# A change to a kernel

A Trainium2 kernel in Tile for eight cores. Each change is traced through the code before it is run; then its result is given, and at the end why.

## The inputs

From the reference program:

~~~python
D_MODEL = 2048
BATCH = 1
SEQ = 512
DEPTH = 1
D_MIX = D_MODEL
WIDTH_A = D_MIX // 2
WIDTH_B = D_MIX - WIDTH_A
CHUNK = 128
HEADS_A = 8
DH_A = WIDTH_A // HEADS_A
HEADS_B = 16
DH_B = WIDTH_B // HEADS_B
Q_BLOCK = 128
EPS = 1e-6
SPLIT_SIZES = (WIDTH_A, WIDTH_A, WIDTH_A, WIDTH_B, WIDTH_B, WIDTH_B, WIDTH_B, HEADS_B)
D_IN = sum(SPLIT_SIZES)
kernel_name = "hybrid_gmlp_forgetting_attn_block"
_drawn_inputs = setup_float32
def setup_float32(seed: int = 0) -> dict:
    key = jax.random.key(0)
    ks = jax.random.split(key, 16)
    f32 = jnp.float32
    nrm = lambda k, shape: jax.random.normal(k, shape, dtype=f32)
    row_scale = (1.0 / jnp.sqrt(jnp.arange(1, CHUNK + 1, dtype=f32)))[None, None, :, None]
    b_f = jnp.linspace(1.0, 5.0, HEADS_B, dtype=f32)[None, :] + 0.1 * nrm(ks[11], (DEPTH, HEADS_B))
    return {
        "x": nrm(ks[0], (BATCH, SEQ, D_MODEL)),
        "c": nrm(ks[1], (BATCH, D_MODEL)),
        "norm_g": 1.0 + 0.1 * nrm(ks[2], (DEPTH, D_MODEL)),
        "w_ada": nrm(ks[3], (DEPTH, D_MODEL, 3 * D_MODEL)) * D_MODEL ** -0.5,
        "b_ada": 0.01 * nrm(ks[4], (DEPTH, 3 * D_MODEL)),
        "w_in": nrm(ks[5], (DEPTH, D_MODEL, D_IN)) * D_MODEL ** -0.5,
        "ln_v_g": 1.0 + 0.1 * nrm(ks[6], (DEPTH, WIDTH_A)),
        "ln_v_b": 0.01 * nrm(ks[7], (DEPTH, WIDTH_A)),
        "w_s": nrm(ks[8], (DEPTH, HEADS_A, CHUNK, CHUNK)) * row_scale,
        "b_s": 1.0 + 0.1 * nrm(ks[9], (DEPTH, HEADS_A, CHUNK)),
        "b_f": b_f,
        "w_out": nrm(ks[10], (DEPTH, D_MIX, D_MODEL)) * D_MIX ** -0.5,
        "final_g": 1.0 + 0.1 * nrm(ks[12], (D_MODEL,)),
    }
def setup_float32(seed=0):
    import zlib
    import numpy as np
    out = dict(_drawn_inputs(seed))
    spreads = {}
    factors = {'b_ada': 4.974, 'ln_v_b': 8.0}
    for name, (base, spread) in spreads.items():
        noise = np.random.default_rng([zlib.crc32(name.encode()), seed]).standard_normal(out[name].shape)
        drawn = base * np.exp(spread * noise) if base else spread * noise
        out[name] = __import__('jax').numpy.asarray(drawn.astype(out[name].dtype))
    for name, factor in factors.items():
        out[name] = (out[name] * factor).astype(out[name].dtype)
    return out
def setup_inputs():
    return {k: jnp.asarray(v).astype(jnp.bfloat16) for k, v in setup_float32(0).items()}
~~~

## The kernel

This version passes the check below.

~~~python
from contextlib import ExitStack
from concourse import mybir
import concourse.bass as bass
bf = mybir.dt.bfloat16
f32 = mybir.dt.float32
i32 = mybir.dt.int32
ACT = mybir.ActivationFunctionType
ALU = mybir.AluOpType
AX = mybir.AxisListType
ET = mybir.EngineType
PS = bass.MemoryType.PSUM
EPS = 1e-6
NEG = -1.0e30
def input_shard_spec():
    r = ("core_a", "core_b", "hbm")
    return {
        "c": (None, r),
        "w_ada": (None, r, None),
        "ln_v_g": (None, r),
        "ln_v_b": (None, r),
        "w_s": (None, r, None, None),
        "b_s": (None, r, None),
        "b_f": (None, r),
        "w_out": (None, None, r),
        "final_g": (r,),
    }
def kernel(tc, ins, outs):
    nc = tc.nc
    x, c, w_ada, b_ada, w_in = ins["x"], ins["c"], ins["w_ada"], ins["b_ada"], ins["w_in"]
    out = outs[0]
    V, S, T, G, D = nc.vector, nc.scalar, nc.tensor, nc.gpsimd, nc.sync
    dep = lambda a, b: tc.add_manual_dep(
        a.ins, b.ins.name, mybir.DependencyInfo(mybir.DependencyClass.Sync, mybir.DependencyReason.DATA), reason="order")
    with ExitStack() as es:
        sb = es.enter_context(tc.tile_pool(name="sb", bufs=1))
        rot = es.enter_context(tc.tile_pool(name="rot", bufs=2))
        rot3 = es.enter_context(tc.tile_pool(name="rot3", bufs=4))
        pz = es.enter_context(tc.tile_pool(name="pz", bufs=4, space=PS))
        pq = es.enter_context(tc.tile_pool(name="pq", bufs=2, space=PS))
        pt = es.enter_context(tc.tile_pool(name="pt", bufs=1, space=PS))
        pm = es.enter_context(tc.tile_pool(name="pm", bufs=1, space=PS))
        def t(shape, dt, name):
            return sb.tile(shape, dt, name=name)
        modr = [t([128, 9, 16], f32, f"modr{s}") for s in range(2)]
        xq = [t([128, 4, 8, 64], bf, f"xq{q}") for q in range(4)]
        str_ = t([128, 8, 8], f32, "statr")
        gr = t([128, 8, 2], f32, "gater")
        yr = [t([128, 8, 2, 128], bf, f"yr{i}") for i in range(4)]
        fr = [t([128, 8, 129], f32, f"fr{i}") for i in range(4)]
        ident = t([128, 128], bf, "ident")
        G.memset(ident[:], 0.0)
        G.affine_select(out=ident[:], in_=ident[:], compare_op=ALU.not_equal, fill=1.0, base=0,
                        pattern=[[-1, 128]], channel_multiplier=1)
        eps = t([128, 1], f32, "eps")
        G.memset(eps[:], EPS)
        ones = t([128, 128], f32, "ones")
        G.memset(ones[:], 1.0)
        triu = t([128, 128], f32, "triu")
        G.affine_select(out=triu[:], in_=ones[:], compare_op=ALU.is_ge, fill=0.0, base=0,
                        pattern=[[1, 128]], channel_multiplier=-1)
        mneg = t([128, 128], bf, "mneg")
        G.memset(mneg[:], 0.0)
        G.affine_select(out=mneg[:], in_=mneg[:], compare_op=ALU.is_ge, fill=NEG, base=0,
                        pattern=[[-1, 128]], channel_multiplier=1)
        idf = t([128, 128], f32, "idf")
        G.tensor_copy(out=idf[:], in_=ident[:])
        qka = t([128, 4, 2, 2, 68], bf, "qka")
        qa, ka = qka[:, :, 0], qka[:, :, 1]
        G.memset(qa, 8.0)
        scr = t([128, 4], f32, "scr")
        dummy = t([128, 512], bf, "dummy")
        G.memset(dummy[:], 0.0)
        es.enter_context(nc.allow_low_precision(reason="bf16 data path"))
        cc = es.enter_context(tc.collective(
            replica_groups=[list(range(8))],
            shared_outs=[*[b[:, 0:8] for b in modr]] + [b[:] for b in (*xq, str_, gr, *yr, *fr)], sems=16))
        sems = list(cc.sems)
        def bcast(o, i, **kw):
            s = sems.pop(0)
            n = cc.remote_dma_broadcast_einops(o, i, remote_sem=s, **kw)
            trig = cc.last_trigger
            cc.wait_inc(s, n, acquire=[o])
            return trig
        es.enter_context(tc.manual_schedule(engines={ET.PE, ET.Activation, ET.DVE, ET.SP}))
        chain = []
        def load(o, i, gate=4):
            d = D.dma_start(out=o, in_=i)
            if len(chain) >= gate:
                dep(d, chain[-gate])
            chain.append(d)
            return d
        pid = D.partition_id()
        xown = t([64, 2048], bf, "xown")
        D.dma_start(out=xown[:], in_=x[0, bass.ds(pid * 64, 64), :])
        cc2 = t([128, 2], bf, "cc2")
        pack = t([64, 128], bf, "pack")
        wada = [t([128, 2, 2, 1024], bf, f"wada{s}") for s in range(2)]
        wadg = t([128, 2, 2048], bf, "wadg")
        ada_src = w_ada[0, :, 0:4096].rearrange("(k p) (g h c) -> p h k g c", p=128, g=2, h=2)
        S.dma_start(out=wada[0][:, 0, 0], in_=ada_src[:, 0, 0, 0])
        S.dma_start(out=cc2[:], in_=c[0, :].rearrange("(k p) -> p k", p=128))
        S.dma_start(out=wada[0][:, 0, 1], in_=ada_src[:, 0, 0, 1])
        S.activation(out=scr[:, 0:1], in_=eps[:], func=ACT.Gelu)
        load(wada[0][:, 1], ada_src[:, 0, 1])
        D.dma_start(out=pack[0:48, :], in_=b_ada[0, :].rearrange("(k p) -> k p", p=128))
        D.dma_start(out=pack[48:64, :], in_=ins["norm_g"][0, :].rearrange("(k p) -> k p", p=128))
        bsT = t([128, 1], bf, "bsT")
        lng = t([128, 128], bf, "lng")
        lnb = t([128, 128], bf, "lnb")
        bfb = t([128, 2], bf, "bfb")
        wsn = t([128, 128], bf, "wsn")
        fgb = t([128, 256], bf, "fgb")
        w1 = t([128, 16, 386], bf, "w1")
        w2 = t([128, 16, 512], bf, "w2")
        wsrc = w_in[0, :, 0:7168].rearrange("(k p) (g c) -> p k g c", p=128, c=1024)[:, :, :, bass.ds(pid * 128, 128)]
        fsrc = w_in[0, :, bass.ds(pid * 2 + 7168, 2)].rearrange("(k p) c -> p k c", p=128)
        def ld1(k, n):
            for i, g in enumerate((1, 3, 4)):
                load(w1[:, k:k + n, i * 128:(i + 1) * 128], wsrc[:, k:k + n, g])
        def ld2(k, n):
            for i, g in enumerate((0, 2, 5, 6)):
                load(w2[:, k:k + n, i * 128:(i + 1) * 128], wsrc[:, k:k + n, g])
        load(w1[:, :, 384:386], fsrc)
        ld1(0, 4)
        la = load(wada[1][:, 0], ada_src[:, 1, 0])
        load(wada[1][:, 1], ada_src[:, 1, 1])
        D.dma_start(out=bfb[:], in_=ins["b_f"][0, :].unsqueeze(0).to_broadcast([128, 2]))
        ld1(4, 4)
        lb = chain[-3]
        ld1(8, 4)
        ld1(12, 4)
        nw2 = len(chain)
        ld2(0, 4)
        D.dma_start(out=wsn[:], in_=ins["w_s"][0, 0])
        D.dma_start(out=bsT[:], in_=ins["b_s"][0, 0, :].unsqueeze(1))
        ld2(4, 4)
        ld2(8, 4)
        load(wadg[:], w_ada[0, :, 4096:6144].rearrange("(k p) c -> p k c", p=128))
        ld2(12, 4)
        bgb = t([128, 256], bf, "bgb")
        wo = t([128, 16, 256], bf, "wo")
        xs = t([128, 4, 256], bf, "xs")
        D.dma_start(out=bgb[:], in_=b_ada[0, bass.ds(pid * 256 + 4096, 256)].unsqueeze(0).to_broadcast([128, 256]))
        D.dma_start(out=lng[:], in_=ins["ln_v_g"][0, :].unsqueeze(0).to_broadcast([128, 128]))
        D.dma_start(out=lnb[:], in_=ins["ln_v_b"][0, :].unsqueeze(0).to_broadcast([128, 128]))
        load(wo[:, 0:8], ins["w_out"][0, 0:1024].rearrange("(k p) c -> p k c", p=128))
        load(wo[:, 8:16], ins["w_out"][0, 1024:2048].rearrange("(k p) c -> p k c", p=128))
        load(xs[:], x[0, :, bass.ds(pid * 256, 256)].rearrange("(n p) c -> p n c", p=128))
        D.dma_start(out=fgb[:], in_=ins["final_g"][:].unsqueeze(0).to_broadcast([128, 256]))
        th = t([128, 2], f32, "th")
        ch = t([128, 2], f32, "ch")
        cO = t([128, 2], bf, "cO")
        S.activation(out=th[:], in_=cc2[:], func=ACT.Tanh, scale=0.5)
        V.tensor_scalar(out=ch[:], in0=cc2[:], scalar1=0.5, scalar2=None, op0=ALU.mult)
        V.scalar_tensor_tensor(out=cO[:], in0=th[:], scalar=1.0, in1=ch[:], op0=ALU.add, op1=ALU.mult)
        S.activation(out=scr[:, 1:2], in_=eps[:], func=ACT.Sqrt)
        xn = t([64, 2048], bf, "xn")
        sq = xn
        ssum = t([64, 2], f32, "ssum")
        rst = t([64, 1], f32, "rst")
        h0 = 1088
        S.activation(out=sq[:, 0:h0], in_=xown[:, 0:h0], func=ACT.Square, accum_out=ssum[:, 0:1])
        V.scalar_tensor_tensor(out=sq[:, h0:2048], in0=xown[:, h0:2048], scalar=1.0, in1=xown[:, h0:2048],
                               op0=ALU.mult, op1=ALU.mult, accum_out=ssum[:, 1:2])
        V.tensor_scalar(out=ssum[:, 1:2], in0=ssum[:, 1:2], scalar1=1.0 / 2048, scalar2=EPS, op0=ALU.mult, op1=ALU.add)
        S.activation(out=rst[:], in_=ssum[:, 0:1], func=ACT.Sqrt, scale=1.0 / 2048, bias=ssum[:, 1:2])
        V.reciprocal(out=rst[:], in_=rst[:])
        packT = t([128, 64], f32, "packT")
        ps = pt.tile([128, 64], bf, name="t")
        T.transpose(out=ps[:], in_=pack[:], identity=ident[0:64, 0:64])
        S.copy(out=packT[:], in_=ps[:])
        xnT = t([128, 16, 64], bf, "xnT")
        def own(q):
            V.tensor_scalar(out=xn[:, q * 512:(q + 1) * 512], in0=xown[:, q * 512:(q + 1) * 512],
                            scalar1=rst[:], scalar2=None, op0=ALU.mult)
            pp = pq.tile([128, 4, 64], bf, name="q")
            for k in range(4):
                T.transpose(out=pp[:, k, :], in_=xn[:, (q * 4 + k) * 128:(q * 4 + k + 1) * 128],
                            identity=ident[0:64, 0:64])
            return pp
        def own2(q, pp):
            tt = V.tensor_tensor(out=xnT[:, q * 4:(q + 1) * 4, :], in0=pp[:],
                            in1=packT[:, 48 + q * 4:52 + q * 4].unsqueeze(2).to_broadcast([128, 4, 64]), op=ALU.mult)
            return tt, bcast(xq[q][:], xnT[:, q * 4:(q + 1) * 4, :], repeat="R p k t -> S p k R t")
        hT = t([128, 16, 512], bf, "hT")
        asc = t([128, 2, 16], f32, "asc")
        for s in range(2):
            G.tensor_copy(out=modr[s][:, 8, 0:8], in_=packT[:, s * 8:8 + s * 8])
            G.tensor_scalar(out=modr[s][:, 8, 8:16], in0=packT[:, 16 + s * 8:24 + s * 8], scalar1=1.0, scalar2=None,
                            op0=ALU.add)
        def gemv(s):
            gp = pt.tile([128, 16], f32, name="t")
            for g in range(2):
                for j in range(8):
                    col = g * 8 + j
                    for kk in range(2):
                        T.matmul(out=gp[:, col:col + 1], lhsT=wada[s][:, kk, g, j * 128:(j + 1) * 128],
                                 rhs=cO[:, kk:kk + 1], start=(kk == 0), stop=(kk == 1))
            ms = t([128, 16], f32, f"ms{s}")
            cp = S.copy(out=ms[:], in_=gp[:])
            bcast(modr[s][:, 0:8], ms[:], repeat="R p f -> S p R f")
            return cp
        def coef(s):
            V.tensor_reduce(out=asc[:, s], in_=modr[s][:].rearrange("p r f -> p f r"), axis=AX.X, op=ALU.add)
        def make_h(k):
            V.tensor_scalar(out=hT[:, k, :], in0=xq[k // 4][:, k % 4].rearrange("p r t -> p (r t)"),
                            scalar1=asc[:, k // 8, 8 + k % 8:9 + k % 8], scalar2=asc[:, k // 8, k % 8:k % 8 + 1], op0=ALU.mult, op1=ALU.add)
        def warm(n):
            wz = pt.tile([128, 512], f32, name="t")
            for _ in range(n):
                T.matmul(out=wz[:], lhsT=ident[:], rhs=dummy[:], start=True, stop=True)
        gemv(0)
        p0 = own(0)
        dep(la, own2(0, p0)[0])
        p1_ = own(1)
        own2(1, p1_)
        p2_ = own(2)
        dep(own2(2, p2_)[1], la)
        p3_ = own(3)
        dep(own2(3, p3_)[1], lb)
        warm(3)
        coef(0)
        for k in range(8):
            make_h(k)
        z1 = [pz.tile([128, 512], f32, name="z") for _ in range(4)]
        def p1(k, n):
            T.matmul(out=z1[n][:, 0:386], lhsT=hT[:, k, n * 128:(n + 1) * 128], rhs=w1[:, k, :],
                     start=(k == 0), stop=(k == 15))
        for k in range(4):
            for n in range(4):
                p1(k, n)
        gemv(1)
        warm(6)
        for k in range(4, 8):
            for n in range(4):
                p1(k, n)
        coef(1)
        for k in range(8, 16):
            make_h(k)
        for k in range(8, 12):
            for n in range(4):
                p1(k, n)
        wsT = t([128, 128], bf, "wsT")
        ps = pt.tile([128, 128], bf, name="t")
        T.transpose(out=ps[:], in_=wsn[:], identity=ident[:])
        V.tensor_copy(out=wsT[:], in_=ps[:])
        G.affine_select(out=wsT[:], in_=wsT[:], compare_op=ALU.is_ge, fill=0.0, base=0,
                        pattern=[[1, 128]], channel_multiplier=-1)
        va = t([128, 4, 128], f32, "va")
        vb = t([128, 4, 128], bf, "vb")
        st = t([128, 8], f32, "st")
        vsq = t([128, 128], bf, "vsq")
        fz = t([128, 4, 2], f32, "fz")
        S.activation(out=scr[:, 0:1], in_=eps[:], func=ACT.Gelu)
        for n in range(4):
            for k in range(12, 16):
                p1(k, n)
            V.tensor_tensor(out=fz[:, n], in0=z1[n][:, 384:386], in1=bfb[:], op=ALU.add)
            S.activation(out=va[:, n], in_=z1[n][:, 0:128], func=ACT.Gelu, accum_out=st[:, n:n + 1])
            V.tensor_copy(out=qka[:, n, :, :, 0:64],
                          in_=z1[n][:, 128:384].rearrange("p (g h d) -> p g h d", g=2, h=2))
            S.activation(out=vsq[:], in_=va[:, n], func=ACT.Square, accum_out=st[:, 4 + n:5 + n])
        bcast(str_[:], st[:], repeat="R p f -> S p R f")
        z2 = {}
        def p2(k, n):
            if n not in z2:
                z2[n] = pz.tile([128, 512], f32, name="z")
            T.matmul(out=z2[n][:], lhsT=hT[:, k, n * 128:(n + 1) * 128], rhs=w2[:, k, :],
                     start=(k == 0), stop=(k == 15))
        def pair(*ks):
            for k in ks:
                p2(k, 0)
                p2(k, 1)
        fa = t([128, 8], f32, "fa")
        S.activation(out=fa[:], in_=fz[:].rearrange("p n h -> p (n h)"), func=ACT.Softplus, scale=-1.0)
        S.activation(out=scr[:, 1:2], in_=eps[:], func=ACT.Exp)
        qT = t([67, 2, 512], bf, "qT")
        kT = t([67, 2, 512], bf, "kT")
        def tr(src, h):
            ps = pt.tile([128, 512], bf, name="t")
            for n in range(4):
                T.transpose(out=ps[0:67, n * 128:(n + 1) * 128], in_=src[:, n, h, 0:67], identity=ident[:])
            if src is qa:
                V.tensor_scalar(out=qT[:, h, :], in0=ps[0:67, :], scalar1=0.125, scalar2=None, op0=ALU.mult)
            else:
                (S.copy if h else V.tensor_copy)(out=kT[:, h, :], in_=ps[0:67, :])
        pair(0, 1, 2)
        tr(qa, 0)
        pair(3)
        tr(qa, 1)
        Fp = pm.tile([128, 512], f32, name="m")
        T.matmul(out=Fp[:, 0:8], lhsT=triu[:], rhs=fa[:], start=True, stop=False, skip_group_check=True)
        for m in range(3):
            T.matmul(out=Fp[:, 2 * m + 2:8], lhsT=ones[:],
                     rhs=fa[:, 2 * m:2 * m + 2].unsqueeze(1).to_broadcast([128, 3 - m, 2]),
                     start=False, stop=(m == 2), skip_group_check=True)
        nF = t([128, 4, 2], f32, "nF")
        Fv = Fp[:, 0:8].rearrange("p (n h) -> p n h", h=2)
        V.tensor_copy(out=ka[:, :, :, 64], in_=Fv)
        V.tensor_tensor(out=nF[:], in0=Fv, in1=ka[:, :, :, 64], op=ALU.subtract)
        V.tensor_copy(out=ka[:, :, :, 65], in_=nF[:])
        V.tensor_tensor(out=ka[:, :, :, 66], in0=nF[:], in1=ka[:, :, :, 65], op=ALU.subtract)
        pair(4)
        tr(ka, 0)
        pair(5)
        tr(ka, 1)
        PT = {}
        rs = {}
        Pt = {}
        sbk = [pq.tile([128, 512], f32, name="q"), pq.tile([128, 512], f32, name="q")]
        def score(i):
            n, h = units[i]
            L = (n + 1) * 128
            sp = sbk[i % 4]
            T.matmul(out=sp[:, 0:L], lhsT=qT[:, h, n * 128:L], rhs=kT[:, h, 0:L], start=True, stop=False,
                     skip_group_check=True)
            T.matmul(out=sp[:, n * 128:L], lhsT=ident[:], rhs=mneg[:], start=False, stop=True,
                     skip_group_check=True)
            nm = t([128, 1], f32, f"nm{n}{h}")
            V.tensor_reduce(out=nm[:], in_=sp[:, 0:L], axis=AX.X, op=ALU.max, negate=True)
            P = Pt[n, h] = rot3.tile([128, 512], bf, name="P")
            r = rs[n, h] = t([128, 1], f32, f"rs{n}{h}")
            S.activation(out=P[:, 0:L], in_=sp[:, 0:L], func=ACT.Exp, bias=nm[:], accum_out=r[:])
        def ptr(i):
            n, h = units[i]
            L = (n + 1) * 128
            P, r = Pt[n, h], rs[n, h]
            ptp = (pm if i % 2 else pt).tile([128, 512], bf, name="m" if i % 2 else "t")
            for m in range(n + 1):
                T.transpose(out=ptp[:, m * 128:(m + 1) * 128], in_=P[:, m * 128:(m + 1) * 128], identity=ident[:])
            p = PT[n, h] = t([128, 512], bf, f"PT{n}{h}")
            (S.copy if h else V.tensor_copy)(out=p[:, 0:L], in_=ptp[:, 0:L])
            V.reciprocal(out=r[:], in_=r[:])
        units = [(n, h) for n in (3, 2, 1, 0) for h in range(2)]
        sr = t([128, 8], f32, "sr")
        mu = t([128, 4], f32, "mu")
        var = t([128, 4], f32, "var")
        rv = t([128, 4], f32, "rv")
        hv = t([128, 4], f32, "hv")
        wv = t([128, 4], f32, "wv")
        vl = t([128, 4, 128], bf, "vl")
        def ln_a():
            V.tensor_reduce(out=sr[:], in_=str_[:].rearrange("p r f -> p f r"), axis=AX.X, op=ALU.add)
            G.tensor_scalar(out=mu[:], in0=sr[:, 0:4], scalar1=1.0 / 1024, scalar2=None, op0=ALU.mult)
            G.tensor_tensor(out=var[:], in0=mu[:], in1=mu[:], op=ALU.mult)
            G.tensor_scalar(out=hv[:], in0=sr[:, 4:8], scalar1=1.0 / 1024, scalar2=None, op0=ALU.mult)
            G.tensor_tensor(out=var[:], in0=hv[:], in1=var[:], op=ALU.subtract)
            G.tensor_scalar(out=var[:], in0=var[:], scalar1=0.0, scalar2=EPS, op0=ALU.max, op1=ALU.add)
        def ln_b():
            V.tensor_scalar(out=rv[:].bitcast(i32), in0=var[:].bitcast(i32), scalar1=1, scalar2=None,
                            op0=ALU.arith_shift_right)
            V.tensor_scalar(out=rv[:].bitcast(i32), in0=rv[:].bitcast(i32), scalar1=-1, scalar2=0x5F3759DF,
                            op0=ALU.mult, op1=ALU.add)
            G.tensor_scalar(out=hv[:], in0=var[:], scalar1=-0.5, scalar2=None, op0=ALU.mult)
            for _ in range(3):
                G.tensor_tensor(out=wv[:], in0=rv[:], in1=rv[:], op=ALU.mult)
                G.tensor_tensor(out=wv[:], in0=wv[:], in1=hv[:], op=ALU.mult)
                G.tensor_scalar(out=wv[:], in0=wv[:], scalar1=1.5, scalar2=None, op0=ALU.add)
                G.tensor_tensor(out=rv[:], in0=rv[:], in1=wv[:], op=ALU.mult)
        def ln_c(n):
            V.scalar_tensor_tensor(out=va[:, n], in0=va[:, n], scalar=mu[:, n:n + 1], in1=lng[:],
                                   op0=ALU.subtract, op1=ALU.mult)
            V.scalar_tensor_tensor(out=vl[:, n], in0=va[:, n], scalar=rv[:, n:n + 1], in1=lnb[:],
                                   op0=ALU.mult, op1=ALU.add)
        pair(6)
        sbk += [pz.tile([128, 512], f32, name="z"), pz.tile([128, 512], f32, name="z")]
        score(0)
        score(1)
        pair(7)
        score(2)
        ln_a()
        pair(8)
        score(3)
        ptr(0)
        pair(9)
        ln_b()
        score(4)
        ptr(1)
        pair(10)
        score(5)
        ptr(2)
        gp = pm.tile([128, 16], f32, name="m")
        for j in range(16):
            for kk in range(2):
                T.matmul(out=gp[:, j:j + 1], lhsT=wadg[:, kk, j * 128:(j + 1) * 128],
                         rhs=cO[:, kk:kk + 1], start=(kk == 0), stop=(kk == 1))
        gms = t([128, 16], f32, "gms")
        V.tensor_copy(out=gms[:], in_=gp[:])
        bcast(gr[:], gms[:], rearrange="R p (S j) -> S p R j")
        pair(11)
        score(6)
        ptr(3)
        pair(12)
        score(7)
        S.activation(out=scr[:, 2:3], in_=eps[:], func=ACT.Gelu)
        ptr(4)
        pair(13)
        ptr(5)
        ln_c(0)
        ln_c(1)
        pair(14)
        ptr(6)
        gsum = t([128, 2], f32, "gsum")
        V.tensor_reduce(out=gsum[:], in_=gr[:].rearrange("p r f -> p f r"), axis=AX.X, op=ALU.add)
        dg = t([128, 2, 128], f32, "dg")
        for j in range(2):
            V.tensor_scalar(out=dg[:, j], in0=idf[:], scalar1=gsum[:, j:j + 1], scalar2=None, op0=ALU.mult)
        pair(15)
        ptr(7)
        ln_c(2)
        ln_c(3)
        bs2 = t([128, 1], f32, "bs2")
        V.tensor_copy(out=bs2[:], in_=bsT[:])
        mx = t([128, 512], f32, "mx")
        ob = t([128, 4, 128], f32, "ob")
        yT = [t([128, 2, 128], bf, f"yT{n}") for n in range(4)]
        ys = [t([128, 256], bf, f"y{n}") for n in range(4)]
        sgs = {}
        def ev(n):
            z = z2[n]
            V.tensor_copy(out=vb[:, n], in_=z[:, 256:384])
            tg = rot.tile([128, 2, 128], f32, name="tg")
            gu = t([128, 128], f32, f"gu{n}")
            sg = t([128, 2, 128], f32, f"sg{n}")
            zz = z[:].rearrange("p (g c) -> p g c", c=128)[:, 1:4:2]
            S.activation(out=tg[:], in_=zz, func=ACT.Tanh, scale=0.5)
            S.activation(out=gu[:], in_=z[:, 0:128], func=ACT.Gelu)
            V.scalar_tensor_tensor(out=sg[:], in0=tg[:], scalar=1.0, in1=zz, op0=ALU.add, op1=ALU.mult)
            sgs[n] = (gu, sg)
        def ya(n):
            gu, sg = sgs[n]
            V.tensor_tensor(out=gu[:], in0=gu[:], in1=mx[:, n * 128:(n + 1) * 128], op=ALU.mult)
            V.tensor_tensor(out=ys[n][:, 0:128], in0=gu[:], in1=sg[:, 0], op=ALU.mult)
        def pv(n):
            o = pm.tile([128, 512], f32, name="m")
            for h in range(2):
                for m in range(n + 1):
                    T.matmul(out=o[:, h * 64:(h + 1) * 64], lhsT=PT[n, h][:, m * 128:(m + 1) * 128],
                             rhs=vb[:, m, h * 64:(h + 1) * 64], start=(m == 0), stop=(m == n))
            for h in range(2):
                V.tensor_scalar(out=ob[:, n, h * 64:(h + 1) * 64], in0=o[:, h * 64:(h + 1) * 64],
                                scalar1=rs[n, h][:], scalar2=0.5, op0=ALU.mult, op1=ALU.mult)
            V.tensor_tensor(out=ys[n][:, 128:256], in0=ob[:, n], in1=sgs[n][1][:, 1], op=ALU.mult)
        def ytr(n):
            ps = pt.tile([128, 256], bf, name="t")
            for a in range(2):
                T.transpose(out=ps[:, a * 128:(a + 1) * 128], in_=ys[n][:, a * 128:(a + 1) * 128], identity=ident[:])
            V.tensor_copy(out=yT[n][:], in_=ps[:].rearrange("p (a t) -> p a t", a=2))
            bcast(yr[n][:], yT[n][:], repeat="R p a t -> S p R a t")
        def z2r(n, a, b):
            for k in range(a, b):
                p2(k, n)
        gate = t([128, 256], f32, "gate")
        def wmul(e, i, n):
            e.tensor_tensor(out=wo[:, i:i + n], in0=wo[:, i:i + n],
                            in1=gate[:].unsqueeze(1).to_broadcast([128, n, 256]), op=ALU.mult)
        grow = pq.tile([128, 512], f32, name="q")
        for j in range(2):
            T.matmul(out=grow[:, j * 128:(j + 1) * 128], lhsT=ones[:], rhs=dg[:, j], start=True, stop=True)
        V.tensor_tensor(out=gate[:], in0=grow[:, 0:256], in1=bgb[:], op=ALU.add)
        for i in range(0, 8, 2):
            wmul(G, 8 + i, 2)
        ev(0)
        ev(1)
        z2r(2, 0, 3)
        mp = pq.tile([128, 512], f32, name="q")
        for n in range(4):
            T.matmul(out=mp[:, n * 128:(n + 1) * 128], lhsT=wsT[:], rhs=vl[:, n], start=True, stop=True)
        V.tensor_scalar(out=mx[:], in0=mp[:], scalar1=bs2[:], scalar2=0.5, op0=ALU.add, op1=ALU.mult)
        ya(0)
        z2r(2, 3, 5)
        pv(0)
        pv(1)
        ya(1)
        z2r(2, 5, 10)
        ytr(0)
        ytr(1)
        for i in range(0, 8, 2):
            wmul(V, i, 2)
        z2r(2, 10, 16)
        ev(2)
        ya(2)
        z2r(3, 0, 4)
        pv(2)
        ops = {}
        def oproj(n, js):
            if n not in ops:
                ops[n] = pz.tile([128, 512], f32, name="z")
            for j in js:
                T.matmul(out=ops[n][:, 0:256], lhsT=yr[n][:, j % 8, j // 8, :], rhs=wo[:, j, :], start=(j == 0), stop=False)
            if js[-1] == 15:
                T.matmul(out=ops[n][:, 0:256], lhsT=ident[:], rhs=xs[:, n], start=False, stop=True)
        def oev(n):
            op = ops[n]
            snd = rot.tile([128, 129], f32, name="snd")
            junk = rot.tile([128, 256], f32, name="junk")
            S.activation(out=junk[:], in_=op[:, 0:256], func=ACT.Square, accum_out=snd[:, 128:129])
            V.tensor_tensor(out=snd[:, 0:128].bitcast(bf), in0=op[:, 0:256], in1=fgb[:], op=ALU.mult)
            bcast(fr[n][:], snd[:], repeat="R p f -> S p R f")
        def fin(n):
            sst = rot.tile([128, 1], f32, name="sst")
            V.tensor_reduce(out=sst[:], in_=fr[n][:, :, 128:129].rearrange("p r f -> p (r f)"), axis=AX.X, op=ALU.add)
            S.activation(out=sst[:], in_=sst[:], func=ACT.Sqrt, scale=1.0 / 2048, bias=eps[:])
            V.reciprocal(out=sst[:], in_=sst[:])
            o = rot.tile([128, 8, 256], bf, name="o")
            V.tensor_scalar(out=o[:], in0=fr[n][:, :, 0:128].bitcast(bf), scalar1=sst[:], scalar2=None, op0=ALU.mult)
            D.dma_start(out=out[0, n * 128:(n + 1) * 128, :], in_=o[:].rearrange("p r c -> p (r c)"))
        z2r(3, 4, 8)
        ytr(2)
        oproj(0, range(0, 16))
        oev(0)
        z2r(3, 8, 16)
        ev(3)
        ya(3)
        S.activation(out=scr[:, 3:4], in_=eps[:], func=ACT.Sqrt)
        oproj(1, range(0, 8))
        pv(3)
        oproj(1, range(8, 16))
        fin(0)
        ytr(3)
        oev(1)
        oproj(2, range(16))
        oev(2)
        fin(1)
        oproj(3, range(16))
        oev(3)
        fin(2)
        fin(3)
~~~

## The check

Each version is built for the chip and then run in the instruction-level simulator with its race detector on. The run must end, and the outputs must be finite and agree with the reference within bounds. A version can fail by a data race, a semaphore race, a deadlock, NaN or inf, wrong values, a read of memory that it has not written, or a refusal by the build. The simulator fills memory that was never written with NaN and refuses most reads of bytes that still belong to an earlier tile. Tile gives a tile its slot at its first write; tiles of one tag take their slots in the order in which the code first writes them, while other ready work may be reordered; a deadlock over slots is found when the kernel is built.

## Change 1, to the kernel above

~~~diff
--- before.py
+++ after.py
@@ -214,13 +214,15 @@
         dep(la, own2(0, p0)[0])
         p1_ = own(1)
         own2(1, p1_)
+        coef(0)
+        make_h(0)
+        make_h(1)
         p2_ = own(2)
         dep(own2(2, p2_)[1], la)
         p3_ = own(3)
         dep(own2(3, p3_)[1], lb)
         warm(3)
-        coef(0)
-        for k in range(8):
+        for k in range(2, 8):
             make_h(k)
         z1 = [pz.tile([128, 512], f32, name="z") for _ in range(4)]
         def p1(k, n):
@@ -240,12 +242,6 @@
         for k in range(8, 12):
             for n in range(4):
                 p1(k, n)
-        wsT = t([128, 128], bf, "wsT")
-        ps = pt.tile([128, 128], bf, name="t")
-        T.transpose(out=ps[:], in_=wsn[:], identity=ident[:])
-        V.tensor_copy(out=wsT[:], in_=ps[:])
-        G.affine_select(out=wsT[:], in_=wsT[:], compare_op=ALU.is_ge, fill=0.0, base=0,
-                        pattern=[[1, 128]], channel_multiplier=-1)
         va = t([128, 4, 128], f32, "va")
         vb = t([128, 4, 128], bf, "vb")
         st = t([128, 8], f32, "st")
@@ -259,7 +255,8 @@
             S.activation(out=va[:, n], in_=z1[n][:, 0:128], func=ACT.Gelu, accum_out=st[:, n:n + 1])
             V.tensor_copy(out=qka[:, n, :, :, 0:64],
                           in_=z1[n][:, 128:384].rearrange("p (g h d) -> p g h d", g=2, h=2))
-            S.activation(out=vsq[:], in_=va[:, n], func=ACT.Square, accum_out=st[:, 4 + n:5 + n])
+            V.scalar_tensor_tensor(out=vsq[:], in0=va[:, n], scalar=1.0, in1=va[:, n], op0=ALU.mult, op1=ALU.mult,
+                                   accum_out=st[:, 4 + n:5 + n])
         bcast(str_[:], st[:], repeat="R p f -> S p R f")
         z2 = {}
         def p2(k, n):
@@ -277,7 +274,7 @@
         qT = t([67, 2, 512], bf, "qT")
         kT = t([67, 2, 512], bf, "kT")
         def tr(src, h):
-            ps = pt.tile([128, 512], bf, name="t")
+            ps = (pq if src is ka else pt).tile([128, 512], bf, name="q" if src is ka else "t")
             for n in range(4):
                 T.transpose(out=ps[0:67, n * 128:(n + 1) * 128], in_=src[:, n, h, 0:67], identity=ident[:])
             if src is qa:
@@ -288,6 +285,12 @@
         tr(qa, 0)
         pair(3)
         tr(qa, 1)
+        wsT = t([128, 128], bf, "wsT")
+        ps = pt.tile([128, 128], bf, name="t")
+        T.transpose(out=ps[:], in_=wsn[:], identity=ident[:])
+        V.tensor_copy(out=wsT[:], in_=ps[:])
+        G.affine_select(out=wsT[:], in_=wsT[:], compare_op=ALU.is_ge, fill=0.0, base=0,
+                        pattern=[[1, 128]], channel_multiplier=-1)
         Fp = pm.tile([128, 512], f32, name="m")
         T.matmul(out=Fp[:, 0:8], lhsT=triu[:], rhs=fa[:], start=True, stop=False, skip_group_check=True)
         for m in range(3):
@@ -302,12 +305,12 @@
         V.tensor_tensor(out=ka[:, :, :, 66], in0=nF[:], in1=ka[:, :, :, 65], op=ALU.subtract)
         pair(4)
         tr(ka, 0)
+        tr(ka, 1)
         pair(5)
-        tr(ka, 1)
         PT = {}
         rs = {}
         Pt = {}
-        sbk = [pq.tile([128, 512], f32, name="q"), pq.tile([128, 512], f32, name="q")]
+        sbk = []
         def score(i):
             n, h = units[i]
             L = (n + 1) * 128
@@ -329,7 +332,7 @@
             for m in range(n + 1):
                 T.transpose(out=ptp[:, m * 128:(m + 1) * 128], in_=P[:, m * 128:(m + 1) * 128], identity=ident[:])
             p = PT[n, h] = t([128, 512], bf, f"PT{n}{h}")
-            (S.copy if h else V.tensor_copy)(out=p[:, 0:L], in_=ptp[:, 0:L])
+            (S.copy if h and n != 3 else V.tensor_copy)(out=p[:, 0:L], in_=ptp[:, 0:L])
             V.reciprocal(out=r[:], in_=r[:])
         units = [(n, h) for n in (3, 2, 1, 0) for h in range(2)]
         sr = t([128, 8], f32, "sr")
@@ -357,29 +360,30 @@
                 G.tensor_tensor(out=wv[:], in0=wv[:], in1=hv[:], op=ALU.mult)
                 G.tensor_scalar(out=wv[:], in0=wv[:], scalar1=1.5, scalar2=None, op0=ALU.add)
                 G.tensor_tensor(out=rv[:], in0=rv[:], in1=wv[:], op=ALU.mult)
-        def ln_c(n):
-            V.scalar_tensor_tensor(out=va[:, n], in0=va[:, n], scalar=mu[:, n:n + 1], in1=lng[:],
-                                   op0=ALU.subtract, op1=ALU.mult)
-            V.scalar_tensor_tensor(out=vl[:, n], in0=va[:, n], scalar=rv[:, n:n + 1], in1=lnb[:],
-                                   op0=ALU.mult, op1=ALU.add)
+        def ln_c():
+            for n in range(4):
+                G.tensor_scalar(out=va[:, n], in0=va[:, n], scalar1=mu[:, n:n + 1], scalar2=rv[:, n:n + 1],
+                                op0=ALU.subtract, op1=ALU.mult)
+            G.tensor_tensor(out=va[:], in0=va[:], in1=lng[:].unsqueeze(1).to_broadcast([128, 4, 128]), op=ALU.mult)
+            G.tensor_tensor(out=vl[:], in0=va[:], in1=lnb[:].unsqueeze(1).to_broadcast([128, 4, 128]), op=ALU.add)
+        ln_a()
+        sbk += [pz.tile([128, 512], f32, name="z"), pz.tile([128, 512], f32, name="z")]
+        sbk += [pq.tile([128, 512], f32, name="q"), pq.tile([128, 512], f32, name="q")]
+        score(0)
         pair(6)
-        sbk += [pz.tile([128, 512], f32, name="z"), pz.tile([128, 512], f32, name="z")]
-        score(0)
         score(1)
+        ln_b()
+        ln_c()
         pair(7)
         score(2)
-        ln_a()
         pair(8)
         score(3)
         ptr(0)
         pair(9)
-        ln_b()
         score(4)
         ptr(1)
         pair(10)
-        score(5)
-        ptr(2)
-        gp = pm.tile([128, 16], f32, name="m")
+        gp = pt.tile([128, 16], f32, name="t")
         for j in range(16):
             for kk in range(2):
                 T.matmul(out=gp[:, j:j + 1], lhsT=wadg[:, kk, j * 128:(j + 1) * 128],
@@ -387,6 +391,8 @@
         gms = t([128, 16], f32, "gms")
         V.tensor_copy(out=gms[:], in_=gp[:])
         bcast(gr[:], gms[:], rearrange="R p (S j) -> S p R j")
+        score(5)
+        ptr(2)
         pair(11)
         score(6)
         ptr(3)
@@ -396,8 +402,6 @@
         ptr(4)
         pair(13)
         ptr(5)
-        ln_c(0)
-        ln_c(1)
         pair(14)
         ptr(6)
         gsum = t([128, 2], f32, "gsum")
@@ -405,25 +409,21 @@
         dg = t([128, 2, 128], f32, "dg")
         for j in range(2):
             V.tensor_scalar(out=dg[:, j], in0=idf[:], scalar1=gsum[:, j:j + 1], scalar2=None, op0=ALU.mult)
+        bs2 = t([128, 1], f32, "bs2")
+        V.tensor_scalar(out=bs2[:], in0=bsT[:], scalar1=0.5, scalar2=None, op0=ALU.mult)
         pair(15)
-        ptr(7)
-        ln_c(2)
-        ln_c(3)
-        bs2 = t([128, 1], f32, "bs2")
-        V.tensor_copy(out=bs2[:], in_=bsT[:])
         mx = t([128, 512], f32, "mx")
-        ob = t([128, 4, 128], f32, "ob")
         yT = [t([128, 2, 128], bf, f"yT{n}") for n in range(4)]
         ys = [t([128, 256], bf, f"y{n}") for n in range(4)]
         sgs = {}
         def ev(n):
             z = z2[n]
-            V.tensor_copy(out=vb[:, n], in_=z[:, 256:384])
             tg = rot.tile([128, 2, 128], f32, name="tg")
             gu = t([128, 128], f32, f"gu{n}")
             sg = t([128, 2, 128], f32, f"sg{n}")
             zz = z[:].rearrange("p (g c) -> p g c", c=128)[:, 1:4:2]
             S.activation(out=tg[:], in_=zz, func=ACT.Tanh, scale=0.5)
+            S.mul(vb[:, n], z[:, 256:384], 0.5)
             S.activation(out=gu[:], in_=z[:, 0:128], func=ACT.Gelu)
             V.scalar_tensor_tensor(out=sg[:], in0=tg[:], scalar=1.0, in1=zz, op0=ALU.add, op1=ALU.mult)
             sgs[n] = (gu, sg)
@@ -432,15 +432,15 @@
             V.tensor_tensor(out=gu[:], in0=gu[:], in1=mx[:, n * 128:(n + 1) * 128], op=ALU.mult)
             V.tensor_tensor(out=ys[n][:, 0:128], in0=gu[:], in1=sg[:, 0], op=ALU.mult)
         def pv(n):
-            o = pm.tile([128, 512], f32, name="m")
+            o = pq.tile([128, 512], f32, name="q")
             for h in range(2):
                 for m in range(n + 1):
                     T.matmul(out=o[:, h * 64:(h + 1) * 64], lhsT=PT[n, h][:, m * 128:(m + 1) * 128],
                              rhs=vb[:, m, h * 64:(h + 1) * 64], start=(m == 0), stop=(m == n))
             for h in range(2):
-                V.tensor_scalar(out=ob[:, n, h * 64:(h + 1) * 64], in0=o[:, h * 64:(h + 1) * 64],
-                                scalar1=rs[n, h][:], scalar2=0.5, op0=ALU.mult, op1=ALU.mult)
-            V.tensor_tensor(out=ys[n][:, 128:256], in0=ob[:, n], in1=sgs[n][1][:, 1], op=ALU.mult)
+                V.scalar_tensor_tensor(out=ys[n][:, 128 + h * 64:192 + h * 64], in0=o[:, h * 64:(h + 1) * 64],
+                                       scalar=rs[n, h][:], in1=sgs[n][1][:, 1, h * 64:(h + 1) * 64],
+                                       op0=ALU.mult, op1=ALU.mult)
         def ytr(n):
             ps = pt.tile([128, 256], bf, name="t")
             for a in range(2):
@@ -454,30 +454,31 @@
         def wmul(e, i, n):
             e.tensor_tensor(out=wo[:, i:i + n], in0=wo[:, i:i + n],
                             in1=gate[:].unsqueeze(1).to_broadcast([128, n, 256]), op=ALU.mult)
-        grow = pq.tile([128, 512], f32, name="q")
+        ev(0)
+        z2r(2, 0, 2)
+        ptr(7)
+        grow = pm.tile([128, 512], f32, name="m")
         for j in range(2):
             T.matmul(out=grow[:, j * 128:(j + 1) * 128], lhsT=ones[:], rhs=dg[:, j], start=True, stop=True)
         V.tensor_tensor(out=gate[:], in0=grow[:, 0:256], in1=bgb[:], op=ALU.add)
         for i in range(0, 8, 2):
             wmul(G, 8 + i, 2)
-        ev(0)
         ev(1)
-        z2r(2, 0, 3)
         mp = pq.tile([128, 512], f32, name="q")
         for n in range(4):
             T.matmul(out=mp[:, n * 128:(n + 1) * 128], lhsT=wsT[:], rhs=vl[:, n], start=True, stop=True)
-        V.tensor_scalar(out=mx[:], in0=mp[:], scalar1=bs2[:], scalar2=0.5, op0=ALU.add, op1=ALU.mult)
-        ya(0)
-        z2r(2, 3, 5)
+        S.activation(out=mx[:], in_=mp[:], func=ACT.Identity, scale=0.5, bias=bs2[:])
+        z2r(2, 2, 4)
         pv(0)
         pv(1)
+        ya(0)
         ya(1)
-        z2r(2, 5, 10)
+        z2r(2, 4, 9)
         ytr(0)
         ytr(1)
         for i in range(0, 8, 2):
             wmul(V, i, 2)
-        z2r(2, 10, 16)
+        z2r(2, 9, 16)
         ev(2)
         ya(2)
         z2r(3, 0, 4)
@@ -502,9 +503,9 @@
             V.tensor_reduce(out=sst[:], in_=fr[n][:, :, 128:129].rearrange("p r f -> p (r f)"), axis=AX.X, op=ALU.add)
             S.activation(out=sst[:], in_=sst[:], func=ACT.Sqrt, scale=1.0 / 2048, bias=eps[:])
             V.reciprocal(out=sst[:], in_=sst[:])
-            o = rot.tile([128, 8, 256], bf, name="o")
-            V.tensor_scalar(out=o[:], in0=fr[n][:, :, 0:128].bitcast(bf), scalar1=sst[:], scalar2=None, op0=ALU.mult)
-            D.dma_start(out=out[0, n * 128:(n + 1) * 128, :], in_=o[:].rearrange("p r c -> p (r c)"))
+            o = xq[n][:].rearrange("p k r t -> p (k r t)").rearrange("p (r c) -> p r c", r=8)
+            V.tensor_scalar(out=o, in0=fr[n][:, :, 0:128].bitcast(bf), scalar1=sst[:], scalar2=None, op0=ALU.mult)
+            D.dma_start(out=out[0, n * 128:(n + 1) * 128, :], in_=xq[n][:].rearrange("p k r t -> p (k r t)"))
         z2r(3, 4, 8)
         ytr(2)
         oproj(0, range(0, 16))
@@ -516,9 +517,9 @@
         oproj(1, range(0, 8))
         pv(3)
         oproj(1, range(8, 16))
-        fin(0)
         ytr(3)
         oev(1)
+        fin(0)
         oproj(2, range(16))
         oev(2)
         fin(1)
~~~

### Trace

1. The hunks in order:
   - `coef(0)`, `make_h(0)` and `make_h(1)` move before `own(2)`; the later loop runs 2..7.
   - The `wsT` block moves from before the last p1 groups to after `tr(qa, 1)`; tag "t".
   - The square of `va[:, n]` goes from ScalarE to VectorE; writes `vsq` and `st[:, 4+n]`.
   - `tr(ka, h)` takes `pq` "q" tiles; both halves come before `pair(5)`.
   - `sbk` becomes [z, z, q, q] instead of [q, q, z, z].
   - The P-transpose evacuation for n=3, h=1 goes to VectorE.
   - `ln_c` is rewritten on GpSimd; `ln_a`, `ln_b` and `ln_c` move earlier.
   - The gate gemv takes "t" instead of "m" and comes before `score(5)`.
   - `bs2` holds half the bias; `ob` goes; `vb` is written by `S.mul` with 0.5; `pv` uses "q" and one fused op.
   - `grow` takes "m"; `ptr(7)` moves after `ev(0)`; `mx` goes to ScalarE.
   - `fin` builds its output in `xq[n]`; `fin(0)` moves after `oev(1)`.

2. Early `coef(0)`: can VectorE stall on something that needs `own(2)`? It reads `modr[0]`, rows 0..7 from all cores' `gemv(0)` and row 8 from the GpSimd copies of `packT`; both are coded earlier. `gemv(0)` needs only `wada[0]` and `cO`. `make_h(0)` needs `xq[0]`, sent by `own2(0, p0)`. The load `la` depends on `own2(0)`'s multiply, which precedes `coef(0)` on VectorE, and the q2 trigger depends on `la`. No edge leads from `own(2)` back to `modr[0]` or `xq[0]` on any core, so no cycle forms. The indices 0, 1, then 2..7 cover slices 0..7 of `hT` once.

3. Square on VectorE: `va[:, n]` is written by the Gelu on ScalarE, and Tile adds the wait. `st` has 8 columns: ScalarE writes 0..3, VectorE 4..7, all before `bcast(str_[:], st[:])`. Both SBUF inputs start at partition 0, so the two-quadrant hang in the Trainium skill's VectorE page does not arise. The same op form with `accum_out` already computes `ssum[:, 1:2]`.

4. Tag "t", one slot, in first-write order from `tr(qa,0)` on: `tr(qa,0)`, `tr(qa,1)`, `wsT`'s ps, ptr(0), gate `gp`, ptr(2), ptr(4), ptr(6), ytr(0).. Each is evacuated by a copy coded before the next first write: ptr(0) by VectorE, `gp` by `gms`, ptr(2) by VectorE. Tag "m": Fp, ptr(1), ptr(3), ptr(5), ptr(7), `grow`. Fp's last reader is the `nF` subtract, before ptr(1); ptr(7) is read by `S.copy` after `ev(0)`, before `grow`. Neither chain has an old reader coded behind a new writer.

5. Tag "q", two slots: four `own` tiles, tr(ka,0), tr(ka,1), sbk[2], sbk[3], mp, pv(0), pv(1), pv(2), pv(3). First writes of sbk[2] and sbk[3] come at score(2) and score(3); the ka copies are coded before. sbk[2] is last read by score(6)'s Exp, sbk[3] by score(7)'s, both before mp. pv(1) may need mp's slot: the `mx` activation is issued before pv(0). pv(2) and pv(3) follow the earlier fused readers. It closes.

6. Tag "z", four slots: z1 ×4, z2[0], z2[1], sbk[0], sbk[1], z2[2], z2[3], ops ×4. Does z2[2] now write too early, with `ev(1)` behind it? `z2r(2, 0, 2)` comes after `ev(0)` and after score(4) and score(5), so z2[0], sbk[0] and sbk[1] all have readers issued earlier. z2[1] is not needed for this slot. VectorE's queue before `ev(0)` ends with `bs2`; it waits on `gr`, whose trigger follows `gms`, far earlier. z2[3] comes after `ev(2)`, and ops[0] still finds a slot. No slot cycle.

7. Scores and P: `sbk[i % 4]` has four entries before score(0). `rot3` has four P slots; score(4) reuses slot 0 after ptr(0), score(5) after ptr(1), score(6) after ptr(2), score(7) after ptr(3). The middle trip score(5), now after the gate gemv, still follows ptr(1). ptr(7) writes `PT[0,1]` and its `rs` reciprocal before pv(0).

8. LayerNorm on GpSimd: all operands are SBUF (`va`, `mu`, `rv`, `lng`, `lnb`, `vl`), so the Trainium skill's PSUM ban on GpSimd is respected. The pointer scalars are [128,1] f32 and share a dtype. The value is ((va − mu)·rv)·g + b, equal to the former order up to rounding. The broadcast has the shape [128,4,128]. `va` is overwritten only after the VectorE squares, through Tile's dependency. GpSimd is outside `manual_schedule`, yet its data edges hold: `rv` ends before `ln_c`, and `vl` before mp. Partition for partition, no core reads another's share. `ln_a` waits on `str_`, and every core sends `st` without needing VectorE work after `ln_a`.

9. Factors: `vb` = 0.5·z, exact in bf16 scaling, so pv gives 0.5·(P·v), then times `rs` and sg; the former product had rs·0.5·sg. `mx` = 0.5·mp + 0.5·b, formerly (mp + b)·0.5. The fused op takes one PSUM input (`o`), with SBUF `rs` and sg, which the Trainium skill's one-PSUM-input rule allows. The slices 128+64h..192+64h fill columns 128..255. pv(n) reads `vb[:, 0..n]`: ev(0) and ev(1) precede pv(1), ev(2) pv(2), ev(3) pv(3). Heads 0 and 1 in one bank run one after the other; the second start clears bits only after the first group is complete.

10. Output in `xq[n]`: 4·8·64 = 2048 bf16 per partition, contiguous, viewed as [128,8,256]; `fr[n][:, :, 0:128].bitcast(bf)` is [128,8,256]. Could a remote write still land there? Each `xq[q]` gets one broadcast, and `make_h` acquires its full count before reading. `fin(n)` writes on VectorE after all make_h reads, which sit in the same engine's earlier order with tracked dependencies. The output DMA reads after the write, and each n has its own buffer, so no remote write is outstanding.

11. Tail: `oev(1)` before `fin(0)` needs `yr[1]` and ops[1]. `snd` for n=2 waits for the n=0 broadcast, already issued. The 16 broadcasts pop semaphores in the same program order. SBUF shrinks by the two "o" slots and `ob`.

12. Every suspicion closes. The riskiest new access is `fin`'s write to the shared `xq[n]`, closed by the acquire in `cc.wait_inc(s, n, acquire=[o])` ahead of `make_h`. The next is GpSimd's two pointer scalars, with legal memories and dtypes. The forecast is a pass.

Verdict before the run: it passes the check (chance of passing: 83 in 100).

### Result

The version passed the check.

## Why change 1 passed

A near version deadlocked:

~~~text
concourse.bass_interp.DeadlockException: Deadlock detected!
Tile t_683 (needed by I-684, InstMatmult from kernel.py::333) is waiting for a slot of tag 't' (without tag= or offset=, a tile's tag is its name) of pool 'pt' (bufs=1); all of that tag's slots are held by t_642.
If the tiles on a line above must be live at the same time, raise bufs= for their tag or give some of them another tag.
Core 0, ins I-685, InstMatmult from kernel.py::333 deadlocked waiting for instruction I-684, InstMatmult from kernel.py::333 to start in instruction I-685
[cut]
~~~

From that version to this one:

~~~diff
--- before.py
+++ after.py
@@ -390,8 +390,8 @@
                          rhs=cO[:, kk:kk + 1], start=(kk == 0), stop=(kk == 1))
         gms = t([128, 16], f32, "gms")
+        V.tensor_copy(out=gms[:], in_=gp[:])
+        bcast(gr[:], gms[:], rearrange="R p (S j) -> S p R j")
         score(5)
         ptr(2)
-        V.tensor_copy(out=gms[:], in_=gp[:])
-        bcast(gr[:], gms[:], rearrange="R p (S j) -> S p R j")
         pair(11)
         score(6)
~~~

The change moves the gate `gp` into pool `pt`, tag "t", which has `bufs=1`, and `ptr(2)` takes its tile from that tag too, since 2 is even. The line that keeps this right is `V.tensor_copy(out=gms[:], in_=gp[:])`, coded before `score(5)` and `ptr(2)`. VectorE then reads `gp` out, the slot frees, and the transposes of `ptr(2)` can take it.

The near version had that copy after `ptr(2)`. Unit 2 is (2, 0), so `ptr(2)` evacuates with `V.tensor_copy` and then runs a `V.reciprocal`, both ahead of the `gms` copy. PE and DVE stand in `tc.manual_schedule`, so their code order is kept. The transposes waited for the slot, the slot for the `gms` copy, and that copy stood behind an evacuation that waited for the transposes. The message reports the one slot of tag 't' in pool 'pt' held by t_642, with t_683 waiting; likely these are `gp` and `ptr(2)`'s `ptp`. The rule of slots comes from the message and the `bufs=1` line, the cycle from the code. The build found it, so there was no program to reach a chip.

Before the change `gp` used tag "m", whose next user is `ptr(3)`, after the copy.

The trace in hindsight. Step 4 decided it: it lists tag "t" as one slot, puts the gate `gp` between ptr(0) and ptr(2), and closes with the `gms` copy coded before the next first write. That is the very order the near version broke. The recounts hold: `units[2]` is (2, 0), four `sbk` entries, 16 broadcasts, and 4·8·64 = 2048 elements. The pass settles, for the check only, the early `coef(0)`, the slot chains of "q" and "z", the GpSimd LayerNorm operands and the reuse of `xq[n]`. Their behaviour on a chip is not run.

To carry over. When a tile moves to a tag with one slot under a manual schedule, check that its last reader is coded ahead of any instruction on that reader's engine that waits for the tag's next tile.
